# A change to a kernel

A Trainium2 kernel in Tile. Each change is traced through the code before it is run; then its result is given, and at the end why.

## The inputs

From the reference program:

~~~python
D_MODEL = 1024
BATCH = 1
SEQ = 256
DEPTH = 1
HGRN_HEADS = 8
HGRN_DK = D_MODEL // HGRN_HEADS
HGRN_DV = D_MODEL // HGRN_HEADS
HGRN_CHUNK = 64
MOBA_HEADS = 8
MOBA_HD = D_MODEL // MOBA_HEADS
MOBA_BLOCK = 256
MOBA_TOPK = 3
MOBA_QCHUNK = 16
ROPE_THETA = 10000.0
D_FF = ((8 * D_MODEL + 3 * 256 - 1) // (3 * 256)) * 256
N_PROJ = 2 * HGRN_HEADS * HGRN_DK + 2 * HGRN_HEADS * HGRN_DV + 3 * MOBA_HEADS * MOBA_HD + 2 * D_MODEL
DN_ALPHA = (2.0 * DEPTH) ** 0.25
DN_BETA = (8.0 * DEPTH) ** -0.25
LN_EPS = 1e-5
RMS_EPS = 1e-6
kernel_name = 'hybrid_hgrn2_moba_deepnorm'
_drawn_inputs = setup_inputs
def setup_inputs(seed: int = 0) -> dict:
    key = jax.random.key(seed)
    ks = jax.random.split(key, 16)
    def nrm(k, shape, scale):
        return jax.random.normal(k, shape, jnp.float32) * scale
    d_a = HGRN_HEADS * HGRN_DV
    d_b = MOBA_HEADS * MOBA_HD
    return {
        'x': nrm(ks[0], (BATCH, SEQ, D_MODEL), 1.0),
        'w_in': nrm(ks[1], (DEPTH, D_MODEL, N_PROJ), D_MODEL ** -0.5),
        'lb_logits': nrm(ks[2], (DEPTH + 1, HGRN_HEADS * HGRN_DK), 0.1),
        'hgrn_norm_w': 1.0 + nrm(ks[3], (DEPTH, d_a), 0.02),
        'w_branch_a': nrm(ks[4], (DEPTH, d_a, D_MODEL), d_a ** -0.5),
        'w_branch_b': nrm(ks[5], (DEPTH, d_b, D_MODEL), d_b ** -0.5),
        'b_gate': nrm(ks[6], (DEPTH, 2 * D_MODEL), 0.1),
        'w_out': nrm(ks[7], (DEPTH, D_MODEL, D_MODEL), D_MODEL ** -0.5 * DN_BETA),
        'ln1_w': 1.0 + nrm(ks[8], (DEPTH, D_MODEL), 0.02),
        'ln1_b': nrm(ks[9], (DEPTH, D_MODEL), 0.02),
        'w_ffn_in': nrm(ks[10], (DEPTH, D_MODEL, 2 * D_FF), D_MODEL ** -0.5),
        'w_ffn_down': nrm(ks[11], (DEPTH, D_FF, D_MODEL), D_FF ** -0.5 * DN_BETA),
        'ln2_w': 1.0 + nrm(ks[12], (DEPTH, D_MODEL), 0.02),
        'ln2_b': nrm(ks[13], (DEPTH, D_MODEL), 0.02),
    }
def setup_inputs(seed=0):
    import zlib
    import numpy as np
    out = dict(_drawn_inputs(seed))
    spreads = {}
    factors = {'lb_logits': 8.0,
     'hgrn_norm_w': 24.97,
     'b_gate': 7.994,
     'ln1_w': 2.88,
     'ln1_b': 2.726,
     'ln2_w': 24.012,
     'ln2_b': 22.881,
     'w_branch_b': 3.19}
    for name, (base, spread) in spreads.items():
        noise = np.random.default_rng([zlib.crc32(name.encode()), seed]).standard_normal(out[name].shape)
        drawn = base * np.exp(spread * noise) if base else spread * noise
        out[name] = jnp.asarray(drawn.astype(out[name].dtype))
    for name, factor in factors.items():
        out[name] = (out[name] * factor).astype(out[name].dtype)
    return out
~~~

## The kernel

This version passes the check below.

~~~python
import math
from contextlib import ExitStack
import numpy as np
import concourse.bass as bass
import concourse.tile as tile
from concourse import mybir
from concourse._compat import with_exitstack
F32 = mybir.dt.float32
F32R = mybir.dt.float32r
U32 = mybir.dt.uint32
AF = mybir.ActivationFunctionType
ALU = mybir.AluOpType
PSUM = bass.MemoryType.PSUM
P = 128
T = 256
NT = T // P
D = 1024
KC = D // P
H = 8
FF = 2816
NF = FF // P
LEVELS = 7
ALPHA = 2.0 ** 0.25
LN_EPS = 1e-5
RMS_EPS = 1e-6
SCALE = P ** -0.5
NEG = -1e30
LOOKAHEAD = 3
WARM = 7 * [128] + [64]
FIRST = 256
EARLY = 4
HOLD_IN = 2
HOLD_DOWN = 3
DOWN = "PSSPSSPSPPP"
FAST = tuple(range(2, 2 + DOWN.count("S")))
PLAIN = tuple(q for q in range(NF // 2) if q not in FAST)
SEQUENCE = [(FAST if s == "S" else PLAIN)[DOWN[:i].count(s)] for i, s in enumerate(DOWN)]
C_ID = 0
C_COS = C_ID + P
C_SIN = C_COS + T
C_CAUSAL = C_SIN + T
C_MASK = C_CAUSAL + 3 * P
C_END = C_MASK + LEVELS * P
ORDER = np.concatenate([np.arange(P), np.arange(T - 1, P - 1, -1)])
def shape_constants():
    c = np.zeros((P, C_END), np.float32)
    i = np.arange(P)
    c[:, C_ID:C_ID + P] = np.eye(P, dtype=np.float32)
    c[:, C_CAUSAL:C_CAUSAL + P] = np.where(i[None, :] <= i[:, None], 0.0, NEG)
    c[:, C_CAUSAL + 2 * P:C_MASK] = np.where(i[None, :] >= i[:, None], 0.0, NEG)
    half = P // 2
    inv = np.float32(10000.0) ** (-np.arange(half, dtype=np.float32) / np.float32(half))
    ang = np.arange(T, dtype=np.float32)[:, None] * inv.astype(np.float32)[None, :]
    cos = np.cos(ang.astype(np.float64)).astype(np.float32)[ORDER].T
    sin = np.sin(ang.astype(np.float64)).astype(np.float32)[ORDER].T
    c[:, C_COS:C_COS + T] = np.concatenate([cos, cos], 0)
    c[:, C_SIN:C_SIN + T] = np.concatenate([-sin, sin], 0)
    for l in range(LEVELS):
        n = 2 ** l
        b, r = i >> (l + 1), (i >> l) & 1
        m = (b[:, None, None, None] == np.arange(64 // n)[None, :, None, None]) & \
            (r[:, None, None, None] == np.arange(2)[None, None, :, None]) & np.ones((1, 1, 1, n), bool)
        c[:, C_MASK + l * P:C_MASK + (l + 1) * P] = m.reshape(P, P)
    return c
def plan():
    tiles = []
    def add(w, k0, kn, c0, n, held=False):
        tiles.append((w, k0, kn, c0 if isinstance(c0, tuple) else (c0,), n, held))
    def feat(w, c0, n):
        for c in range(c0, c0 + n, 256):
            add(w, 0, 8, c, 256)
    def tok(w, c0, n):
        for c in range(c0, c0 + n, 512):
            add(w, 0, 4, c, 512)
            add(w, 4, 4, c, 512)
    feat("w_in", 0, 1024)
    tok("w_in", 2048, 1024)
    tok("w_in", 3072, 1024)
    tok("w_in", 6144, 512)
    tok("w_in", 8192, 1024)
    for c in range(2):
        if c == 1:
            tok("w_in", 6144 + 512, 512)
        for j in range(2 * c, 2 * c + 2):
            feat("w_in", 5120 + j * 256, 256)
            feat("w_in", 4096 + j * 256, 256)
    tok("w_in", 7168, 1024)
    tok("w_branch_a", 0, 1024)
    tok("w_branch_b", 0, 1024)
    for k in range(0, KC, 2):
        add("w_out", k, 2, 0, 1024)
    for j in range(0, EARLY, 2):
        for k in range(0, KC, 4):
            add("w_ffn_in", k, 4, (j * P, FF + j * P), 256, j < HOLD_IN)
    for j in range(EARLY, NF, 2):
        add("w_ffn_in", 0, 8, j * P, 256)
        add("w_ffn_in", 0, 8, FF + j * P, 256)
    for q in SEQUENCE:
        add("w_ffn_down", 2 * q, 2, 0, 1024)
    return tiles
@with_exitstack
def hybrid_layer_kernel(ctx: ExitStack, tc, x, xw, vecs, bias, wts, ln1_w, ln1_b, ln2_w, ln2_b, consts, out):
    nc = tc.nc
    pool = lambda name, bufs, **kw: ctx.enter_context(tc.tile_pool(name=name, bufs=bufs, **kw))
    cp = pool("cp", 1)
    wraw = pool("wraw", 3)
    whi = pool("whi", 4)
    wlo = pool("wlo", 4)
    big = pool("big", 12)
    sm = pool("sm", 2)
    klp = pool("klp", 1)
    mm = pool("mm", 4, space=PSUM)
    aux = pool("aux", 4, space=PSUM)
    def slot(name, dt=F32):
        return big.tile([P, 2048], dt, tag="s8", name=name)
    def r32(ap):
        return ap.bitcast(F32)
    class Pair:
        def __init__(self, name):
            self.parts = [slot(f"{name}{i}", F32R).rearrange("p (k u t) -> p k u t", k=KC // 2, u=2)
                          for i in range(2)]
        def __getitem__(self, key):
            u, ks, ts = key
            if isinstance(ks, int):
                i, ks = divmod(ks, KC // 2)
            else:
                i, k0 = divmod(ks.start, KC // 2)
                ks = slice(k0, k0 + ks.stop - ks.start)
            return self.parts[i][:, ks, u, ts]
        def both(self, k):
            i, k = divmod(k, KC // 2)
            return self.parts[i][:, k, :, :]
        class Part:
            def __init__(self, pair, u):
                self.pair, self.u = pair, u
            def __getitem__(self, key):
                _, ks, ts = key
                return self.pair[self.u, ks, ts]
    loads = []
    for i, (w, k0, k, _, _, held) in enumerate(plan()):
        fast = w == "w_ffn_down" and k0 // 2 in FAST
        loads += [(i, k, held, kind) for kind in (("corners", "sums") if fast else ("plain",))]
    ready = []
    corners = {}
    state = {"next": 0}
    def split(dst_h, dst_l, src):
        nc.scalar.copy(dst_h, src)
        nc.vector.tensor_sub(dst_l, src, r32(dst_h))
    def ks_of(pieces):
        at = np.cumsum((0,) + tuple(pieces))
        return [slice(int(a), int(b)) for a, b in zip(at[:-1], at[1:])]
    def stage(pieces=None, eng=nc.vector):
        i = state["next"]
        if i >= len(loads):
            return
        state["next"] += 1
        i, k, held, kind = loads[i]
        if kind != "plain":
            list(stage_fast(i, kind))
            return
        src = wts[i].rearrange("p (k c) -> p k c", k=k)
        view = lambda z: z.rearrange("p (k c) -> p k c", k=k)
        raw = view(wraw.tile([P, 2048], F32, tag="raw", name=f"raw{i}"))
        if held:
            h, l = view(slot(f"wh{i}", F32R)), view(slot(f"wl{i}", F32R))
        else:
            h = view(whi.tile([P, 2048], F32R, tag="h", name=f"wh{i}"))
            l = view(wlo.tile([P, 2048], F32R, tag="l", name=f"wl{i}"))
        for ks in ks_of(pieces or (k,)):
            nc.sync.dma_start(raw[:, ks, :], src[:, ks, :])
            nc.scalar.copy(h[:, ks, :], raw[:, ks, :])
            yield
            eng.tensor_sub(l[:, ks, :], raw[:, ks, :], r32(h[:, ks, :]))
            yield
        ready.append((h, l))
    def stage_fast(i, kind):
        view = lambda z: z.rearrange("p (b c) -> p b c", b=4)
        if kind == "corners":
            raw = corners[i] = view(wraw.tile([P, 2048], F32, tag="raw", name=f"raw{i}"))
            nc.sync.dma_start(raw, view(wts[i]))
            src, n = raw[:, 1:4, :], 3
        else:
            b = corners.pop(i)
            src, n = view(wraw.tile([P, 2048], F32, tag="raw", name=f"sum{i}")), 4
            nc.vector.tensor_sub(src[:, 0:2, :], b[:, 1:3, :], b[:, 0:1, :].to_broadcast([P, 2, 512]))
            nc.vector.tensor_add(src[:, 2, :], b[:, 2, :], src[:, 0, :])
            nc.vector.tensor_sub(src[:, 3, :], b[:, 3, :], src[:, 2, :])
            yield
        h = view(whi.tile([P, 2048], F32R, tag="h", name=f"wh{kind}{i}"))[:, 0:n, :]
        l = view(wlo.tile([P, 2048], F32R, tag="l", name=f"wl{kind}{i}"))[:, 0:n, :]
        nc.scalar.copy(h, src)
        yield
        nc.vector.tensor_sub(l, src, r32(h))
        yield
        ready.append((h, l))
    def fetch(ahead=LOOKAHEAD):
        while state["next"] < len(loads) and len(ready) < 1 + ahead:
            list(stage())
        return ready.pop(0)
    def prefetch(n):
        for _ in range(n):
            list(stage())
    xp = Pair("xp")
    xTh, xTl = Pair.Part(xp, 0), Pair.Part(xp, 1)
    vec = cp.tile([P, 3 * H], F32, tag="vec", name="vec")
    cst = cp.tile([P, C_END], F32, tag="cst", name="cst")
    ident = cst[:, C_ID:C_ID + P]
    causal = cst[:, C_CAUSAL:C_MASK]
    cos = cst[:, C_COS:C_COS + T]
    sin = cst[:, C_SIN:C_SIN + T]
    masks = cst[:, C_MASK:C_END].bitcast(U32).rearrange("p (l t) -> p l t", l=LEVELS)
    ones = cp.tile([P, P], F32R, tag="ones", name="ones")
    half = cp.tile([P, 4], F32, tag="half", name="half")
    nw = vec[:, 16:24]
    lb = cp.tile([P, 2 * H], F32, tag="lb", name="lb")
    def lower_bounds():
        lbm = cp.tile([P, 4 * H], F32, tag="lbm", name="lbm")
        nc.vector.tensor_max(lbm[:, 0:H], vec[:, 0:H], vec[:, H:2 * H])
        nc.vector.tensor_sub(lbm[:, H:2 * H], vec[:, 0:H], lbm[:, 0:H])
        nc.vector.tensor_sub(lbm[:, 2 * H:3 * H], vec[:, H:2 * H], lbm[:, 0:H])
        lbe = cp.tile([P, 4 * H], F32, tag="lbe", name="lbe")
        nc.scalar.activation(lbe[:, 0:2 * H], lbm[:, H:3 * H], AF.Exp)
        nc.vector.tensor_add(lbe[:, 2 * H:3 * H], lbe[:, 0:H], lbe[:, H:2 * H])
        nc.vector.reciprocal(lbe[:, 3 * H:4 * H], lbe[:, 2 * H:3 * H])
        nc.vector.tensor_mul(lb[:, 0:H], lbe[:, 0:H], lbe[:, 3 * H:4 * H])
        nc.vector.tensor_scalar(lb[:, H:2 * H], lb[:, 0:H], -1.0, 1.0, op0=ALU.mult, op1=ALU.add)
    def feat_pair(name, ah=None, al=None):
        ah, al = (xTh, xTl) if ah is None else (ah, al)
        wh, wl = fetch()
        ps = mm.tile([P, 2, T], F32, tag="mm", name=name)
        for f in range(2):
            feat_steps(ps[:, f, :], wh, wl, f, ah, al, range(KC))
        return ps
    def wide_pair(name, a, p, tag):
        wh, wl = fetch()
        pss = []
        for f in range(2):
            ps = p.tile([P, 2, T], F32, tag=tag, name=f"{name}{f}")
            wcol = slice(f * P, (f + 1) * P)
            for k in range(KC):
                nc.tensor.matmul(ps, wh[:, k, wcol], a.both(k), start=(k == 0), stop=False)
                nc.tensor.matmul(ps[:, 0, :], wl[:, k, wcol], a[0, k, slice(0, T)],
                                 start=False, stop=(k == KC - 1))
            pss.append(ps)
        return pss
    def feat_steps(ps, wh, wl, f, ah, al, ks, k0=0):
        wcol = slice(f * P, (f + 1) * P)
        for k in ks:
            kk = k0 + k
            nc.tensor.matmul(ps, wh[:, k, wcol], ah[:, kk, :], start=(kk == 0), stop=False)
            nc.tensor.matmul(ps, wh[:, k, wcol], al[:, kk, :], start=False, stop=False)
            nc.tensor.matmul(ps, wl[:, k, wcol], ah[:, kk, :], start=False, stop=(kk == KC - 1))
    def feat_first(pss, k, wh, wl):
        kk = k % 2
        for fs in [(0, 1), range(2, 8)] if k == 0 else [range(8)]:
            for f in fs:
                wcol = slice(f * P, (f + 1) * P)
                nc.tensor.matmul(pss[f], wh[:, kk, wcol], xTh[:, k, :], start=(k == 0), stop=False)
                nc.tensor.matmul(pss[f], wh[:, kk, wcol], xTl[:, k, :], start=False, stop=False)
            for f in fs:
                wcol = slice(f * P, (f + 1) * P)
                nc.tensor.matmul(pss[f], wl[:, kk, wcol], xTh[:, k, :], start=False, stop=False)
    def feat_last(pss, wh, wl):
        for f, ps in enumerate(pss):
            feat_steps(ps, wh, wl, f, xTh, xTl, (0, 1), KC - 2)
    def tok_chunk(name, evac, ah=None, al=None):
        ah, al = (xTh, xTl) if ah is None else (ah, al)
        pss = [mm.tile([P, 512], F32, tag="mm", name=f"{name}_{t}") for t in range(NT)]
        for q in range(2):
            wh, wl = fetch()
            for t in range(NT):
                ts = slice(t * P, (t + 1) * P)
                for k in range(4):
                    kk = 4 * q + k
                    nc.tensor.matmul(pss[t], ah[:, kk, ts], wh[:, k, :], start=(kk == 0), stop=False)
                    nc.tensor.matmul(pss[t], al[:, kk, ts], wh[:, k, :], start=False, stop=False)
                    nc.tensor.matmul(pss[t], ah[:, kk, ts], wl[:, k, :], start=False, stop=(kk == KC - 1))
            if q == 1:
                for t in range(NT):
                    evac(t, pss[t])
            yield
    halves = lambda z: z.rearrange("p (u h t) -> p u h t", u=NT, h=H)
    Fg, Kt, Qg = halves(slot("Fg")), halves(slot("Kt")), halves(slot("Qg"))
    by_half = lambda ps: ps.rearrange("p (u t) -> p u t", u=NT)
    def forget(h, ps):
        nc.scalar.activation(Kt[:, :, h, :], by_half(ps), AF.Sigmoid, scale=-1.0)
        nc.scalar.activation(Fg[:, :, h, :], by_half(ps), AF.Sigmoid)
        nc.vector.tensor_scalar(Fg[:, :, h, :], Fg[:, :, h, :], lb[:, H + h:H + h + 1], lb[:, h:h + 1],
                                op0=ALU.mult, op1=ALU.add)
    ET = mybir.EngineType
    with tc.manual_schedule(engines={ET.PE, ET.DVE, ET.Activation}):
        first = [slot(f"xw{k}")[:, 0:T + D] for k in range(KC)]
        cuts = [[0, FIRST, D], [0, D // 2, D]] + [[0, D]] * (KC - 2)
        for k in range(KC):
            cut = [0] + [T + c for c in cuts[k][1:]]
            for c0, c1 in zip(cut[:-1], cut[1:]):
                nc.sync.dma_start(first[k][:, c0:c1], xw[:, k, c0:c1])
        nc.sync.dma_start(vec, vecs)
        act = cp.tile([P, 2], F32, tag="act", name="act")
        one = nc.const_aps.tensor(1.0, [P, P], F32)
        nc.vector.memset(act, 0.0)
        nc.scalar.activation(act[:, 0:1], act[:, 1:2], AF.Exp)
        nc.scalar.copy(ones, one)
        warm = aux.tile([P, P], F32, tag="aux", name="warm")
        for n in WARM:
            nc.tensor.matmul(warm[:, 0:n], one, one[:, 0:n], start=True, stop=True)
        nc.vector.memset(half, -0.5)
        hf = [p.tile([P, T], F32, tag=tag, name=f"hf{f}")
              for f, (p, tag) in enumerate([(mm, "mm")] * 4 + [(aux, "aux")] * 4)]
        for i in range(KC // 2):
            wh, wl = [p.tile([P, 2048], F32R, tag=tag, name=f"f{tag}{i}").rearrange("p (k c) -> p k c", k=2)
                      for p, tag in ((whi, "h"), (wlo, "l"))]
            for k in range(2 * i, 2 * i + 2):
                split(xTh[:, k, :], xTl[:, k, :], first[k][:, 0:T])
                for c0, c1 in zip(cuts[k][:-1], cuts[k][1:]):
                    split(wh[:, k % 2, c0:c1], wl[:, k % 2, c0:c1], first[k][:, T + c0:T + c1])
                if k < KC - 2:
                    feat_first(hf, k, wh, wl)
        feat_last(hf, wh, wl)
        lower_bounds()
        prefetch(1)
        for f in range(8):
            forget(f, hf[f])
            if f == 3:
                prefetch(1)
    tc.keep_in_program_order(nc.sync.dma_start(cst, consts))
    for j in range(4):
        ps = feat_pair(f"hq{j}")
        sg = sm.tile([P, 2, T], F32, tag="sg", name=f"sgq{j}")
        nc.scalar.activation(sg, ps, AF.Sigmoid)
        for f in range(2):
            h = 2 * j + f
            nc.vector.scalar_tensor_tensor(Qg[:, :, h, :], by_half(ps[:, f, :]), lb[:, H + h:H + h + 1],
                                           by_half(sg[:, f, :]), op0=ALU.mult, op1=ALU.mult)
    hv = slot("hv").rearrange("p (t d) -> p t d", t=NT)
    hgs = slot("hgs").rearrange("p (t d) -> p t d", t=NT)
    yah = slot("yah", F32R).rearrange("p (h t) -> p h t", h=H)
    yal = slot("yal", F32R).rearrange("p (h t) -> p h t", h=H)
    def free_view(ap, offset, dims):
        return bass.AP(ap.tensor, ap.offset + offset, [ap.ap[0]] + dims)
    def earlier(z, n, h0=0, nh=H):
        return free_view(z, h0 * P, [[P, nh], [2 * n, 64 // n], [H * P + n, NT], [1, n]])
    def later(z, n, h0=0, nh=H):
        return free_view(z, h0 * P + n, [[P, nh], [2 * n, 64 // n], [H * P - n, NT], [1, n]])
    def hgrn_steps():
        Qt, SD = halves(slot("Qt")), halves(slot("SD"))
        Tt = slot("Tt")
        nc.vector.tensor_mul(Qt, Qg, Fg)
        up, down = slice(0, P // 2), slice(P // 2, P)
        kq, half_sum, kqp = slot("kq"), slot("hs"), slot("kqp", F32R)
        def fold(dst, src, cols, a, b):
            s = half_sum[a, cols]
            nc.scalar.copy(s, src[b, :])
            nc.vector.tensor_add(s, src[a, :], s)
            nc.scalar.copy(dst[a, :], s)
            nc.vector.tensor_sub(dst[b, :], s, r32(dst[a, :]))
        flat = lambda z: z.rearrange("p u h t -> p (u h t)")
        nc.vector.tensor_mul(kq, flat(Kt), flat(Qg))
        fold(kqp, kq, slice(0, 2048), up, down)
        yield
        for g in range(4):
            ps = aux.tile([P, 4, P], F32, tag="aux", name=f"sd{g}")
            cs = slice(g * 512, (g + 1) * 512)
            row = ps.rearrange("p h t -> p (h t)")
            nc.tensor.matmul(row, ones, kqp[:, cs], start=True, stop=True)
            nc.vector.tensor_tensor(SD[:, g // 2, 4 * (g % 2):4 * (g % 2) + 4, :], ps,
                                    ident[:, None, :].to_broadcast([P, 4, P]), op=ALU.mult)
        yield
        tot, size = Fg, NT * H * P
        off = 0
        for l in range(LEVELS):
            n = 2 ** l
            nb = 64 // n
            flat = lambda z: z.rearrange("p h b u i -> p (h b) u i")
            if l == 0:
                pr = klp.tile([P, H * P], F32, tag="kl", name="pr")
                prp = slot("prp", F32R)[:, 0:H * P]
                nc.vector.tensor_mul(pr.rearrange("p (a u i) -> p a u i", u=NT, i=n),
                                     flat(later(Qt, n)), flat(earlier(Kt, n)))
                fold(prp, pr, slice(0, H * P), down, up)
            else:
                KL = klp.tile([P, H, P], F32, tag="kl", name=f"kl{l}")
                nc.scalar.copy(KL.rearrange("p h (b u i) -> p h b u i", u=NT, i=n), earlier(Kt, n))
            for g in range(2):
                ps = aux.tile([P, 4, P], F32, tag="aux", name=f"sc{l}_{g}")
                if l == 0:
                    row, cs = ps.rearrange("p h t -> p (h t)"), slice(g * 512, (g + 1) * 512)
                    nc.tensor.matmul(row, ones, prp[:, cs], start=True, stop=True)
                for a in range(4 if l > 0 else 0):
                    h = 4 * g + a
                    nc.tensor.matmul(ps[:, a, :], KL[:, h, :], later(Qt, n, h, 1), start=True, stop=True)
                m = masks[:, l, :].rearrange("p (b u i) -> p b u i", u=NT, i=n)
                nc.vector.copy_predicated(later(SD, n, 4 * g, 4),
                                          m[:, None, :, :, :].to_broadcast([P, 4, nb, NT, n]),
                                          ps.rearrange("p a (b u i) -> p a b u i", u=NT, i=n))
            first = free_view(tot, 0, [[2, H * nb], [size // NT + 1, NT], [0, n]])
            second = free_view(tot, 1, [[2, H * nb], [size // NT - 1, NT], [0, n]])
            nc.vector.tensor_mul(flat(later(Qt, n)), flat(later(Qt, n)), first)
            nc.vector.tensor_mul(flat(earlier(Kt, n)), flat(earlier(Kt, n)), second)
            if l < LEVELS - 1:
                nxt = Tt[:, off:off + size // 2]
                nc.vector.tensor_mul(nxt, free_view(tot, 0, [[2, size // 2]]), free_view(tot, 1, [[2, size // 2]]))
                off += size // 2
                tot, size = nxt, size // 2
            yield
        SL = klp.tile([P, H, P], F32, tag="kl", name="SL")
        for g in range(2):
            ps = aux.tile([P, 4, P], F32, tag="aux", name=f"sc7_{g}")
            for a in range(4):
                nc.tensor.matmul(ps[:, a, :], Kt[:, 0, 4 * g + a, :], Qt[:, 1, 4 * g + a, :], start=True, stop=True)
            nc.scalar.copy(SL[:, 4 * g:4 * g + 4, :], ps)
        yield
        on = slot("on").rearrange("p (t d) -> p t d", t=NT)
        for g in range(2):
            for u in range(NT):
                ps = aux.tile([P, 4, P], F32, tag="aux", name=f"o{g}{u}")
                for a in range(4):
                    h = 4 * g + a
                    hd = slice(h * P, (h + 1) * P)
                    if u == 1:
                        nc.tensor.matmul(ps[:, a, :], SL[:, h, :], hv[:, 0, hd], start=True, stop=False)
                    nc.tensor.matmul(ps[:, a, :], SD[:, u, h, :], hv[:, u, hd], start=(u == 0), stop=True)
                sq = sm.tile([P, 4, P], F32, tag="sg", name=f"sq{g}{u}")
                nc.scalar.activation(sq, ps, AF.Square)
                st = sm.tile([P, 12], F32, tag="ost", name=f"ost{g}{u}")
                nc.vector.reduce_sum(st[:, 0:4], sq, axis=mybir.AxisListType.X)
                nc.vector.tensor_scalar(st[:, 4:8], st[:, 0:4], 1.0 / P, RMS_EPS, op0=ALU.mult, op1=ALU.add)
                nc.gpsimd.tensor_tensor(st[:, 8:12], st[:, 4:8], half, op=ALU.pow)
                for a in range(4):
                    hd = slice((4 * g + a) * P, (4 * g + a + 1) * P)
                    nc.vector.scalar_tensor_tensor(on[:, u, hd], ps[:, a, :], st[:, 8 + a:9 + a], hgs[:, u, hd],
                                                   op0=ALU.mult, op1=ALU.mult)
            yield
            for j in range(2):
                h0 = 4 * g + 2 * j
                pt = aux.tile([P, 2, T], F32, tag="aux", name=f"ot{g}{j}")
                for a in range(2):
                    for u in range(NT):
                        hd = slice((h0 + a) * P, (h0 + a + 1) * P)
                        nc.tensor.transpose(pt[:, a, u * P:(u + 1) * P], on[:, u, hd], ident)
                for a in range(2):
                    h = h0 + a
                    nc.scalar.activation(yah[:, h, :], pt[:, a, :], AF.Copy, scale=nw[:, h:h + 1])
                    nc.vector.scalar_tensor_tensor(yal[:, h, :], pt[:, a, :], nw[:, h:h + 1], r32(yah[:, h, :]),
                                                   op0=ALU.mult, op1=ALU.subtract)
        yield
    class Steps:
        def __init__(self):
            self.gens = []
        def step(self, n=1):
            for _ in range(n):
                while self.gens:
                    try:
                        next(self.gens[0])
                        break
                    except StopIteration:
                        self.gens.pop(0)
        def drain(self):
            while self.gens:
                self.step()
    side = Steps()
    side.gens.append(hgrn_steps())
    side.step()
    for c in range(2):
        for _ in tok_chunk(f"hi{c}", lambda t, ps: nc.scalar.copy(hv[:, t, c * 512:(c + 1) * 512], ps)):
            pass
    for c in range(2):
        cs = slice(c * 512, (c + 1) * 512)
        for q, _ in enumerate(tok_chunk(f"hg{c}", lambda t, ps: nc.scalar.activation(hgs[:, t, cs], ps, AF.Silu))):
            side.step(2 if c == 0 and q == 0 else 1)
    mv = slot("mv", F32R)
    mvh, mvl = mv[:, 0:D], mv[:, D:2 * D]
    mv1 = cp.tile([P, D], F32, tag="mv1", name="mv1")
    def values(c):
        cs = slice(c * 512, (c + 1) * 512)
        def evac(t, ps):
            if t == 0:
                split(mvh[:, cs], mvl[:, cs], ps)
            else:
                nc.scalar.copy(mv1[:, cs], ps)
        for _ in tok_chunk(f"mv{c}", evac):
            side.step()
    values(0)
    def gates(name, b0):
        bgr = cp.tile([P, D], F32, tag="bgr", name=f"b{name}")
        tc.keep_in_program_order(nc.sync.dma_start(bgr, bias[:, b0:b0 + D]))
        g = slot(name).rearrange("p (t d) -> p t d", t=NT)
        for c in range(2):
            cs = slice(c * 512, (c + 1) * 512)
            def evac(t, ps):
                nc.vector.tensor_add(g[:, t, cs], ps, bgr[:, cs])
                nc.scalar.activation(g[:, t, cs], g[:, t, cs], AF.Sigmoid)
            for _ in tok_chunk(f"{name}{c}", evac):
                side.step()
        return g
    gb = gates("gb", D)
    qT = slot("qT").rearrange("p (h t) -> p h t", h=H)
    kT = slot("kT").rearrange("p (h t) -> p h t", h=H)
    ybh = slot("ybh", F32R).rearrange("p (h t) -> p h t", h=H)
    ybl = slot("ybl", F32R).rearrange("p (h t) -> p h t", h=H)
    def rope_pair(nm, dst, j):
        if j == 0:
            ps = feat_pair(f"m{nm}{j}")
        else:
            ps = sm.tile([P, 2, T], F32, tag="sg", name=f"z{nm}{j}")
            for f, parts in enumerate(wide_pair(f"m{nm}{j}", xp, mm, "mm")):
                nc.scalar.copy(ps[:, f, :], parts[:, 1, :])
                nc.vector.tensor_add(ps[:, f, :], parts[:, 0, :], ps[:, f, :])
        hs = slice(2 * j, 2 * j + 2)
        bc = lambda z: z[:, None, :].to_broadcast([P, 2, T])
        tmp = sm.tile([P, 2, T], F32, tag="sg", name=f"rt{nm}{j}")
        nc.scalar.copy(tmp[0:64], ps[64:P])
        nc.scalar.copy(tmp[64:P], ps[0:64])
        nc.vector.tensor_mul(dst[:, hs, :], ps, bc(cos))
        nc.gpsimd.tensor_mul(tmp, tmp, bc(sin))
        nc.gpsimd.tensor_add(dst[:, hs, :], dst[:, hs, :], tmp)
    def moba_head(h):
        ps = aux.tile([P, 3 * P], F32, tag="aux", name=f"s{h}")
        nc.tensor.matmul(ps[:, 0:P], qT[:, h, 0:P], kT[:, h, 0:P], start=True, stop=True)
        nc.tensor.matmul(ps[:, P:3 * P], qT[:, h, P:T], kT[:, h, :], start=True, stop=True)
        s = sm.tile([P, 3 * P], F32, tag="ms", name=f"ms{h}")
        st = sm.tile([P, 8], F32, tag="st", name=f"st{h}")
        nc.vector.tensor_tensor(s, ps, causal, op=ALU.add)
        nc.vector.reduce_max(st[:, 0:1], s[:, 0:P], axis=mybir.AxisListType.X)
        nc.vector.reduce_max(st[:, 1:2], s[:, P:3 * P], axis=mybir.AxisListType.X)
        nc.vector.tensor_scalar(st[:, 2:4], st[:, 0:2], -SCALE, None, op0=ALU.mult)
        p = s
        nc.scalar.activation(p[:, 0:P], s[:, 0:P], AF.Exp, bias=st[:, 2:3], scale=SCALE, accum_out=st[:, 4:5])
        nc.scalar.activation(p[:, P:3 * P], s[:, P:3 * P], AF.Exp, bias=st[:, 3:4], scale=SCALE, accum_out=st[:, 5:6])
        nc.vector.reciprocal(st[:, 6:8], st[:, 4:6])
        nc.vector.tensor_scalar(p[:, 0:P], p[:, 0:P], st[:, 6:7], None, op0=ALU.mult)
        nc.vector.tensor_scalar(p[:, P:3 * P], p[:, P:3 * P], st[:, 7:8], None, op0=ALU.mult)
        yield
        pt = aux.tile([P, 3 * P], F32, tag="aux", name=f"pt{h}")
        for b in range(3):
            nc.tensor.transpose(pt[:, b * P:(b + 1) * P], p[:, b * P:(b + 1) * P], ident)
        pTh = sm.tile([P, T], F32R, tag="pTh", name=f"pTh{h}")
        pTl = sm.tile([P, T], F32R, tag="pTl", name=f"pTl{h}")
        p1 = sm.tile([P, P], F32, tag="pT", name=f"p1{h}")
        split(pTh, pTl, pt[:, 0:T])
        nc.scalar.copy(p1, pt[:, T:3 * P])
        hd = slice(h * P, (h + 1) * P)
        po = aux.tile([P, T], F32, tag="aux", name=f"po{h}")
        nc.tensor.matmul(po, mvh[:, hd], pTh, start=True, stop=False)
        nc.tensor.matmul(po, mvl[:, hd], pTh, start=False, stop=False)
        nc.tensor.matmul(po[:, P:T], mv1[:, hd], p1, start=False, stop=False)
        nc.tensor.matmul(po, mvh[:, hd], pTl, start=False, stop=True)
        split(ybh[:, h, :], ybl[:, h, :], po)
        yield
    def moba_heads(h0, n):
        heads = [moba_head(h) for h in range(h0, h0 + n)]
        next(heads[0])
        for i in range(n):
            if i < n - 1:
                next(heads[i + 1])
            next(heads[i])
            yield
    for c in range(2):
        if c == 1:
            values(1)
        for j in range(2 * c, 2 * c + 2):
            rope_pair("k", kT, j)
            side.step()
            rope_pair("q", qT, j)
            side.step()
        side.gens.append(moba_heads(4 * c, 4))
    ga = gates("ga", 0)
    side.step()
    for c in range(2):
        cs = slice(c * 512, (c + 1) * 512)
        for _ in tok_chunk(f"za{c}", lambda t, ps: nc.vector.tensor_mul(ga[:, t, cs], ps, ga[:, t, cs]), yah, yal):
            side.step()
    side.drain()
    mTh = slot("mTh", F32R).rearrange("p (k t) -> p k t", k=KC)
    mTl = slot("mTl", F32R).rearrange("p (k t) -> p k t", k=KC)
    def merge_transposed(c):
        for t in range(NT):
            pt = mm.tile([P, 4, P], F32, tag="mm", name=f"mt{c}{t}")
            for a in range(4):
                nc.tensor.transpose(pt[:, a, :], ga[:, t, c * 512 + a * P:c * 512 + (a + 1) * P], ident)
            ks, ts = slice(4 * c, 4 * c + 4), slice(t * P, (t + 1) * P)
            split(mTh[:, ks, ts], mTl[:, ks, ts], pt)
    def merge_chunk(c):
        cs = slice(c * 512, (c + 1) * 512)
        def merge(t, ps):
            nc.vector.tensor_mul(gb[:, t, cs], ps, gb[:, t, cs])
            nc.vector.tensor_add(ga[:, t, cs], ga[:, t, cs], gb[:, t, cs])
        return tok_chunk(f"zb{c}", merge, ybh, ybl)
    for _ in merge_chunk(0):
        pass
    def bcast(name, w, b):
        t = slot(name).rearrange("p (a d) -> p a d", a=2)
        nc.gpsimd.dma_start(t[:, 0, :], w[0].partition_broadcast(P))
        nc.gpsimd.dma_start(t[:, 1, :], b[0].partition_broadcast(P))
        return t
    def rows_pass(parts, lhs, t, tiles, ktot, first=0):
        ts = slice(t * P, (t + 1) * P)
        lh, ll = lhs
        for ps, n0 in parts:
            ns = slice(n0, n0 + ps.shape[1])
            for k0, wh, wl in tiles:
                for k in range(2):
                    kk = k0 + k
                    nc.tensor.matmul(ps, lh(kk)[:, ts], wh[:, k, ns], start=(kk == first), stop=False)
                    nc.tensor.matmul(ps, lh(kk)[:, ts], wl[:, k, ns], start=False, stop=False)
                    nc.tensor.matmul(ps, ll(kk)[:, ts], wh[:, k, ns], start=False, stop=(kk == ktot - 1))
    def layer_norm(name, t, parts, res, wb, r, alpha=ALPHA, store=None, more=None):
        stats = sm.tile([P, len(parts), 6], F32, tag="bst", name=f"{name}s{t}")
        for i, (ps, n0) in enumerate(parts):
            ns = slice(n0, n0 + ps.shape[1])
            nc.vector.scalar_tensor_tensor(r[:, ns], res[:, ns], alpha, ps, op0=ALU.mult, op1=ALU.add)
            if more is not None and i == len(parts) - 1:
                nc.vector.tensor_add(r[:, ns], r[:, ns], more)
            nc.vector.bn_stats(stats[:, i, :], r[:, ns])
        ag = sm.tile([P, 4], F32, tag="bag", name=f"{name}a{t}")
        nc.vector.bn_aggr(ag[:, 0:2], stats)
        nc.vector.tensor_scalar(ag[:, 2:3], ag[:, 1:2], LN_EPS, None, op0=ALU.add)
        nc.gpsimd.tensor_tensor(ag[:, 3:4], ag[:, 2:3], half[:, 0:1], op=ALU.pow)
        halves = [slice(0, 512), slice(512, D)]
        for ns in halves:
            nc.vector.scalar_tensor_tensor(r[:, ns], r[:, ns], ag[:, 0:1], wb[:, 0, ns],
                                           op0=ALU.subtract, op1=ALU.mult)
        for ns in halves:
            nc.vector.scalar_tensor_tensor(r[:, ns], r[:, ns], ag[:, 3:4], wb[:, 1, ns],
                                           op0=ALU.mult, op1=ALU.add)
            if store is not None:
                nc.sync.dma_start(store[:, ns], r[:, ns])
    def row_parts(name, widths, n0=0):
        parts = []
        for i, (p, w) in enumerate(widths):
            parts.append((p.tile([P, w], F32, tag="aux" if p is aux else "mm", name=f"{name}{i}"), n0))
            n0 += w
        return parts
    xr = slot("xr").rearrange("p (t d) -> p t d", t=NT)
    nc.gpsimd.dma_start(xr, x.rearrange("(t p) d -> p t d", p=P))
    wb1 = bcast("wb1", ln1_w, ln1_b)
    x1 = slot("x1").rearrange("p (t d) -> p t d", t=NT)
    x1p = Pair("x1p")
    apl = [slot(f"ap{i}", F32R).rearrange("p (q u k t) -> p q u k t", q=2, u=2, k=2)
           for i in range((len(PLAIN) + 1) // 2)]
    act_plain = {q: apl[i // 2][:, i % 2] for i, q in enumerate(PLAIN)}
    def fast_parts(i):
        if i == 0:
            tiles = [klp.tile([P, H * P], F32R, tag="kl", name="ash"), cp.tile([P, D], F32R, tag="bgr", name="asl")]
        else:
            both = slot(f"as{i}", F32R)
            tiles = [both[:, 0:1024], both[:, 1024:2048]]
        return [z[:, 0:7 * P].rearrange("p (b t) -> p b t", b=7) for z in tiles]
    act_fast = {}
    def norm1(t):
        layer_norm("n1", t, pss[t], xr[:, t, :], wb1, x1[:, t, :])
    def norm1_transpose(t):
        ts = slice(t * P, (t + 1) * P)
        for g in range(2):
            ps = mm.tile([P, 4, P], F32, tag="mm", name=f"x1t{t}{g}")
            for a in range(4):
                k = 4 * g + a
                nc.tensor.transpose(ps[:, a, :], x1[:, t, k * P:(k + 1) * P], ident)
            ks = slice(4 * g, 4 * g + 4)
            split(x1p[0, ks, ts], x1p[1, ks, ts], ps)
    class FfnEarly:
        def __init__(self, t, i, tiles):
            self.t, self.i, self.j, self.tiles = t, i, 2 * i, tiles
            self.ts = slice(t * P, (t + 1) * P)
            self.ps = mm.tile([P, 2, 256], F32, tag="mm", name=f"fe{self.j}{t}")
        def product(self, q):
            (wh, wl), ps, ts = self.tiles[2 * self.i + q], self.ps, self.ts
            for k in range(4):
                kk = 4 * q + k
                nc.tensor.matmul(ps, x1p[0, kk, ts], wh[:, k, :], start=(kk == 0), stop=False)
                nc.tensor.matmul(ps, x1p[1, kk, ts], wh[:, k, :], start=False, stop=False)
                nc.tensor.matmul(ps, x1p[0, kk, ts], wl[:, k, :], start=False, stop=(kk == KC - 1))
        def silu(self):
            self.sg = sm.tile([P, 256], F32, tag="sg", name=f"se{self.j}{self.t}")
            nc.scalar.activation(self.sg, self.ps[:, 0, :], AF.Silu)
            nc.vector.tensor_mul(self.sg, self.sg, self.ps[:, 1, :])
        def transpose(self):
            pt = aux.tile([P, 2, P], F32, tag="aux", name=f"fet{self.j}{self.t}")
            for a in range(2):
                nc.tensor.transpose(pt[:, a, :], self.sg[:, a * P:(a + 1) * P], ident)
            a = act_plain[self.j // 2]
            split(a[:, 0, :, self.ts], a[:, 1, :, self.ts], pt)
    lhs = (lambda kk: mTh[:, kk, :], lambda kk: mTl[:, kk, :])
    pss = [row_parts(f"wo{t}", [(aux, 512)] * 2) for t in range(NT)]
    with tc.manual_schedule(engines={ET.PE, ET.DVE, ET.Activation}):
        for q, _ in enumerate(merge_chunk(1)):
            if q == 0:
                merge_transposed(0)
        tiles = [(2 * q,) + fetch(0) for q in range(4)]
        wo = lambda t, q, parts=slice(0, 2): rows_pass(pss[t][parts], lhs, t, tiles[q:q + 1], KC)
        wo(0, 0)
        wo(0, 1)
        merge_transposed(1)
        wo(1, 0)
        prefetch(2)
        wo(0, 2)
        wo(0, 3)
        norm1(0)
        prefetch(1)
        wo(1, 1)
        wo(1, 2)
        wo(1, 3, slice(0, 1))
        norm1_transpose(0)
        late = stage()
        next(late)
        wo(1, 3, slice(1, 2))
        early = [ready.pop(0) for _ in range(3)]
        e = [[FfnEarly(t, i, early) for i in range(2)] for t in range(NT)]
        e[0][0].product(0)
        e[0][0].product(1)
        norm1(1)
        e[0][0].silu()
        list(late)
        early.append(ready.pop(0))
        e[0][1].product(0)
        norm1_transpose(1)
        prefetch(2)
        e[0][1].product(1)
        e[0][1].silu()
        e[1][0].product(0)
        e[1][0].product(1)
        e[0][0].transpose()
        e[0][1].transpose()
        e[1][0].silu()
        e[1][1].product(0)
        e[1][1].product(1)
        e[1][0].transpose()
    e[1][1].silu()
    e[1][1].transpose()
    room = slot("room").rearrange("p (n b t) -> p n b t", n=2, b=8)
    for j in range(EARLY, NF, 2):
        q = j // 2
        z = room[:, q % 2]
        gate, up = [z[:, b:b + 4, :].rearrange("p (f t) c -> p f (t c)", f=2) for b in (0, 4)]
        for nm, p, tag, s in [("g", mm, "mm", gate), ("u", aux, "aux", up)]:
            for f, ps in enumerate(wide_pair(f"f{nm}{j}", x1p, p, tag)):
                nc.scalar.copy(s[:, f, :], ps[:, 1, :])
                nc.vector.tensor_add(s[:, f, :], ps[:, 0, :], s[:, f, :])
            if nm == "g":
                nc.scalar.activation(s, s, AF.Silu)
        nc.vector.tensor_mul(gate, gate, up)
        if q in PLAIN:
            split(act_plain[q][:, 0], act_plain[q][:, 1], gate)
            continue
        nc.vector.tensor_add(z[:, 4, :], z[:, 0, :], z[:, 2, :])
        nc.vector.tensor_sub(z[:, 5, :], z[:, 4, :], z[:, 1, :])
        nc.vector.tensor_sub(z[:, 6, :], z[:, 1, :], z[:, 0, :])
        nc.vector.tensor_sub(z[:, 7, :], z[:, 3, :], z[:, 5, :])
        act_fast[q] = fast_parts(FAST.index(q))
        split(*act_fast[q], z[:, 1:8, :])
    wb2 = bcast("wb2", ln2_w, ln2_b)
    bank = lambda p, n: p.tile([P, 512], F32, tag="aux" if p is aux else "mm", name=n)
    p2, p4, p1, p5 = [bank(mm, f"wp{i}") for i in (2, 4, 1, 5)]
    p7, p3, wd0, p6 = [bank(aux, f"wp{i}") for i in (7, 3, 0, 6)]
    shared = (p1, p5, p6, p7)
    lhs = (lambda kk: act_plain[kk // 2][:, 0, kk % 2, :], lambda kk: act_plain[kk // 2][:, 1, kk % 2, :])
    late, early = [(p2, 512), (p3, 0)], [(p4, 512), (wd0, 0)]
    ends = dict(ktot=2 * PLAIN[-1] + 2, first=2 * PLAIN[0])
    def fast(q):
        ah, al = act_fast[q]
        for products in [((p1, 0, 0), (p2, 2, 2), (p3, 6, 1)),
                         ((p4, 1, 3), (p5, 3, 0), (p6, 4, 2), (p7, 5, 1))]:
            wh, wl = fetch()
            for ps, a, b in products:
                start, stop = [ps in shared and q == FAST[i] for i in (0, -1)]
                nc.tensor.matmul(ps, ah[:, a, :], wh[:, b, :], start=start, stop=False)
                nc.tensor.matmul(ps, ah[:, a, :], wl[:, b, :], start=False, stop=False)
                nc.tensor.matmul(ps, al[:, a, :], wh[:, b, :], start=False, stop=stop)
    def into_residual():
        u = slot("u").rearrange("p (b c) -> p b c", b=4)
        first, second = slice(0, 512), slice(512, D)
        res = lambda t, ns, z: nc.vector.scalar_tensor_tensor(x1[:, t, ns], x1[:, t, ns], ALPHA, z,
                                                              op0=ALU.mult, op1=ALU.add)
        nc.scalar.copy(u[:, 0, :], p1)
        res(1, second, p1)
        nc.vector.tensor_add(u[:, 1, :], p6, u[:, 0, :])
        nc.vector.tensor_add(u[:, 2, :], p7, u[:, 1, :])
        nc.vector.tensor_sub(u[:, 3, :], u[:, 1, :], p5)
        res(1, first, u[:, 3, :])
        res(0, second, u[:, 2, :])
        nc.vector.tensor_sub(u[:, 0, :], u[:, 2, :], p5)
        res(0, first, u[:, 0, :])
    held = []
    for i, q in enumerate(SEQUENCE):
        if q in FAST:
            fast(q)
            if q == FAST[-1]:
                into_residual()
            continue
        tile_q = [(2 * q,) + fetch()]
        if i < len(SEQUENCE) - HOLD_DOWN:
            rows_pass(late, lhs, 1, tile_q, **ends)
        else:
            held += tile_q
        rows_pass(early, lhs, 0, tile_q, **ends)
    y = slot("y").rearrange("p (t d) -> p t d", t=NT)
    layer_norm("n2", 0, [(wd0, 0), (p4, 512)], x1[:, 0, :], wb2, y[:, 0, :], alpha=1.0, store=out[0:P, :])
    more = aux.tile([P, 256], F32, tag="aux", name="more")
    with tc.manual_schedule(engines={ET.PE}):
        rows_pass([(p3, 0), (p2[:, 0:256], 512)], lhs, 1, held, **ends)
        rows_pass([(more, 768)], lhs, 1, held, ktot=ends["ktot"], first=held[0][0])
    layer_norm("n2", 1, [(p3, 0), (p2[:, 0:256], 512), (p2[:, 256:512], 768)], x1[:, 1, :], wb2, y[:, 1, :],
               alpha=1.0, store=out[P:T, :], more=more)
_INS = ['x', 'xw', 'vecs', 'bias', 'wts', 'ln1_w', 'ln1_b', 'ln2_w', 'ln2_b', 'consts']
def kernel(**inputs):
    import concourse.bacc as _bacc
    from concourse.bass_utils import run_bass_kernel_spmd as _run
    given = {name: np.asarray(a) for name, a in inputs.items()}
    x = given['x'][0][ORDER]
    given['x'] = x
    by_k = lambda z: z.reshape(KC, P, -1).transpose(1, 0, 2)
    given['xw'] = np.concatenate([by_k(x.T), by_k(given['w_in'][0][:, D:2 * D])], 2)
    given['vecs'] = np.concatenate([given[n].reshape(-1, P) for n in ('lb_logits', 'hgrn_norm_w')]).T
    given['bias'] = np.broadcast_to(given['b_gate'][0], (P, 2 * D))
    given['consts'] = shape_constants()
    given['wts'] = np.stack([
        np.concatenate([given[w][0][k0 * P:(k0 + kn) * P, c:c + n] for c in c0], 1)
        .reshape(kn, P, -1).transpose(1, 0, 2).reshape(P, -1)
        for w, k0, kn, c0, n, _ in plan()])
    nc = _bacc.Bacc("TRN2", target_bir_lowering=False, num_devices=1, dynamic_dma_scratch_size=4096)
    arrays, args = {}, []
    for name in _INS:
        a = np.ascontiguousarray(given[name])
        arrays[f"in_{name}_dram"] = a
        args.append(nc.dram_tensor(f"in_{name}_dram", a.shape, mybir.dt.from_np(a.dtype), kind="ExternalInput").ap())
    args.append(nc.dram_tensor("out_0_dram", (T, D), F32, kind="ExternalOutput").ap())
    with tile.TileContext(nc, schedule_with_timeline_sim=True) as tc:
        hybrid_layer_kernel(tc, *args)
    r = _run(nc, [arrays], core_ids=[0])
    got = np.empty((1, T, D), np.float32)
    got[0, ORDER] = r.results[0]["out_0_dram"]
    return got
~~~

## The check

Each version is built for the chip and then run in the instruction-level simulator with its race detector on. The run must end, and the outputs must be finite and agree with the reference within bounds. A version can fail by a data race, a semaphore race, a deadlock, NaN or inf, wrong values, a read of memory that it has not written, or a refusal by the build. The simulator fills memory that was never written with NaN and refuses most reads of bytes that still belong to an earlier tile. Tile gives a tile its slot at its first write; tiles of one tag take their slots in the order in which the code first writes them, while other ready work may be reordered; a deadlock over slots is found when the kernel is built.

## Change 1, to the kernel above

~~~diff
--- before.py
+++ after.py
@@ -31,7 +31,7 @@
 EARLY = 4
 HOLD_IN = 2
 HOLD_DOWN = 3
-DOWN = "PSSPSSPSPPP"
+DOWN = "SSPSSPSSPPP"
 FAST = tuple(range(2, 2 + DOWN.count("S")))
 PLAIN = tuple(q for q in range(NF // 2) if q not in FAST)
 SEQUENCE = [(FAST if s == "S" else PLAIN)[DOWN[:i].count(s)] for i, s in enumerate(DOWN)]
~~~

### Trace

1. The diff has one hunk. `DOWN` changes from "PSSPSSPSPPP" to "SSPSSPSSPPP". Three names derive from it.
 - S count goes from 5 to 6, so `FAST` becomes (2,3,4,5,6,7) and `PLAIN` becomes (0,1,8,9,10).
 - `SEQUENCE` becomes 2,3,0,4,5,1,6,7,8,9,10; before it was 0,2,3,1,4,5,7,6,8,9,10.
 - Touched: load order, `act_plain`, `act_fast`, `fast_parts` slots of tag "s8", and the start/stop flags on the eight banks p1..p7 and wd0.

2. Do indices still cover every tile? The P count is 5 and the S count 6, total 11 = NF // 2. `FfnEarly` uses `act_plain[0]` and `act_plain[1]`, both in PLAIN. In the FFN loop q=7 now takes the fast branch and q=8, 9, 10 the plain branch, so each q's activations are written under the name its consumer uses.

3. Does tag "s8" with 12 slots still suffice? `apl` has (5+1)//2 = 3 tiles, as before. `fast_parts` now makes as1..as5, one more. At q=10 the live set is x1, two x1p parts, three apl, room and five as: 12. `wb2` is written next; x1p is last read by the final `wide_pair` and room by the last split, and neither depends on `wb2`. Afterwards x1, apl 3, as 5, wb2, u and y make 12. The count closes without a cycle, and no pool grows in bytes.

4. Does weight order match consumption? `plan()` walks `SEQUENCE`, and `loads` expands a fast tile to "corners" then "sums". `fast(q)` calls `fetch()` twice, in that order, and each pair's products are issued before the next fetch. The sums tile reads `corners.pop(i)` while that raw tile is still in wraw: at most corners, sums and the next corners, which is 3 buffers, with sums never waiting on the next corners. The last three entries remain plain, so `held` still takes three tiles of the four in whi and wlo.

5. Who starts each accumulation bank? In `rows_pass`, `start=(kk == first)` with `first=2 * PLAIN[0]` = 0, so p2, p3, p4 and wd0 start when q=0 is processed. In `fast`, `start, stop = [ps in shared and q == FAST[i] for i in (0, -1)]` with `shared = (p1, p5, p6, p7)`. Banks p1, p5, p6, p7 therefore start at q=2, now the very first trip, and stop at q=7. Those four are sound.

6. Trip i=0, q=2: `fast(2)` writes p2 from (p2, 2, 2), p3 from (p3, 6, 1) and p4 from (p4, 1, 3), all with start=False. No start has been issued in these tiles. The banks last held FFN `wide_pair` tiles from tags "mm" and "aux", whose matmuls set the written bits over all 512 columns. The Trainium skill's PSUM page states that a matmul without `first_mm` adds where the bit is set, so the products add onto the old gate/up sums. These values are finite. Trip i=1, q=3 adds likewise.

7. Trip i=2, q=0: `rows_pass(late, lhs, 1, ...)` on p2 and p3, then `rows_pass(early, lhs, 0, ...)` on p4 and wd0. At kk=0 the first product has start=True. By the same page that clears the bank's bits and overwrites. The stale sums disappear, but so do the q=2 and q=3 products in p2, p3 and p4. These matmuls write the same tiles, so Tile keeps them in traced order on the queue, and TensorE completes matmuls in program order, so this happens on every schedule.

8. Middle trip i=3, q=4: `fast(4)` adds to p2, p3, p4 after the start, correctly; q=5, 6, 7 likewise. At i=7 `into_residual()` reads p1, p5, p6, p7, which do contain q=2 and q=3. The seven-product recombination then lacks two of six blocks in p2, p3 and p4 only, so the cross terms do not cancel. At the end `layer_norm` reads p3, p2, p4 with those terms absent, and its normalisation cannot restore them.

9. Is the loss below tolerance? Two of the eleven row blocks of the down projection lose one product each in three of the four output quadrants, and the unmatched Strassen-type terms stay in the shared sums. That is an error comparable to whole blocks of the FFN output, scaled by ln2_w near 24. It exceeds any reasonable bound.

10. Weighing: slots, loads and indices close. The lost contributions in p2, p3, p4 are certain. One competing label is met earlier in time: the accumulation at i=0 onto another tile's PSUM data, which a stale-read check could refuse if it treats an accumulating write as a read; the printed lines do not show that. No NaN source appears, since the earlier contents are finite. The forecast is wrong finite values, with a stale-data refusal as the second possibility.

Verdict before the run: it gives wrong values (chance of passing: 3 in 100).

### Result

The version read memory that it had not written, or went out of bounds.

~~~text
RuntimeError: Attempt to read data for psum tensor wp2_3765 (id: 164) accessed memory that's potentially conflicting with
  - fg181_3599 (line 238, id: 157)
~~~

## Trying a fix

Step 6 found the fault: q=2 accumulates into `wp2` with start=False, over the PSUM data of the earlier tile `fg181`, the second gate bank of j=18. A repair must also prevent step 7's late start. `p3` and `p4` share the slip; `wd0` does not.

~~~diff
--- before.py
+++ after.py
@@ -757,4 +757,5 @@
     late, early = [(p2, 512), (p3, 0)], [(p4, 512), (wd0, 0)]
     ends = dict(ktot=2 * PLAIN[-1] + 2, first=2 * PLAIN[0])
+    opened = dict(ends, first=None)
     def fast(q):
         ah, al = act_fast[q]
@@ -763,5 +764,6 @@
             wh, wl = fetch()
             for ps, a, b in products:
-                start, stop = [ps in shared and q == FAST[i] for i in (0, -1)]
+                start = q == FAST[0]
+                stop = ps in shared and q == FAST[-1]
                 nc.tensor.matmul(ps, ah[:, a, :], wh[:, b, :], start=start, stop=False)
                 nc.tensor.matmul(ps, ah[:, a, :], wl[:, b, :], start=False, stop=False)
@@ -790,8 +792,9 @@
         tile_q = [(2 * q,) + fetch()]
         if i < len(SEQUENCE) - HOLD_DOWN:
-            rows_pass(late, lhs, 1, tile_q, **ends)
+            rows_pass(late, lhs, 1, tile_q, **opened)
         else:
             held += tile_q
-        rows_pass(early, lhs, 0, tile_q, **ends)
+        rows_pass(early[:1], lhs, 0, tile_q, **opened)
+        rows_pass(early[1:], lhs, 0, tile_q, **ends)
     y = slot("y").rearrange("p (t d) -> p t d", t=NT)
     layer_norm("n2", 0, [(wd0, 0), (p4, 512)], x1[:, 0, :], wb2, y[:, 0, :], alpha=1.0, store=out[0:P, :])
~~~

Each of p1 to p7 now starts once, at q=2, over its whole bank; `wd0` starts at q=0. Plain passes add to p2, p3 and p4, and every stop stays put. No tile is added by the patch. The change's fifth `as` tile fills tag "s8" to exactly 12, with `wb2` waiting only on x1p or room. Rounding of one more fast block is the other small risk, so a pass is likely. Chance of passing: 90 in 100.

The patched version passed the check.

The pass confirms that `wp2` no longer meets the earlier tile's data and that the outputs agree; the patched version was not run on a chip. No hunk was tested alone. The patch cures the fault and keeps the new `DOWN`, adding no order. It gives up generality: `start = q == FAST[0]` with `first=None` is right only while `DOWN` begins with "S"; a leading "P" would bring the fault back.

## Why change 1 failed

The rule comes from the PSUM page, the check's text and the message: an accumulating matmul adds to, and so reads, its destination where the written bit is set, and the simulator refuses most reads of bytes still belonging to an earlier tile. In the passing kernel `SEQUENCE` began with 0, and `first=2 * PLAIN[0]` gave p2, p3, p4 and wd0 their start before any fast tile.

A chip would be harmed: by the Trainium skill's PSUM page, the q=0 start clears the bits and overwrites, giving wrong values with no error (not run).

The trace in hindsight. Steps 6 and 7 found the right lines; step 10 misranked them. It called the refusal something "a stale-read check could refuse if it treats an accumulating write as a read; the printed lines do not show that". It left that open and still put wrong values first.

Step 6 itself rested on the PSUM page's rule that such a matmul adds where the bit is set, which uses the old contents. The check refuses such a read of an earlier tile's bytes, and the run stops there, before the overwrite of step 7, so wrong values were never reached.

Both events are certain on every schedule, and the earlier one decides.

The lost q=2 and q=3 products are a real second fault, absent from the patched version because p2, p3 and p4 start at q=2 and `first=None` removes their later start. The slot count in step 3 recounts to 12 and stands.

To carry over. When a change reorders which matmul reaches a PSUM tile first, check that this first matmul has `start=True`. Without it, and with the tile not zeroed before, it adds to the data of the slot's previous tile wherever the written bits are set, and this checker refuses that at once, before any later start can lose products.
